# A change to a kernel

A Trainium2 kernel in Tile. Each change is traced through the code before it is run; then its result is given, and at the end why.

## The inputs

From the reference program:

~~~python
D_MODEL = 1024
BATCH = 1
SEQ = 256
DEPTH = 2
CHUNK = 64
Q_BLOCK = 128
EPS = 1e-6
NEG = -1e30
FOX_HEADS = 4
FOX_DIM = 64
DIFF_HEADS = 4
DIFF_QK = 64
DIFF_V = 2 * DIFF_QK
MLA_HEADS = 4
MLA_NOPE = 64
MLA_ROPE = 32
MLA_V = 64
MLA_Q_RANK = 256
MLA_KV_RANK = 128
ROPE_THETA = 10000.0
D_FF = 2816
CONV_W = 3
MIX_WIDTH = FOX_HEADS * FOX_DIM + DIFF_HEADS * DIFF_V + MLA_HEADS * MLA_V
IN_SIZES = (FOX_HEADS * FOX_DIM, FOX_HEADS * FOX_DIM, FOX_HEADS * FOX_DIM, FOX_HEADS,
            DIFF_HEADS * 2 * DIFF_QK, DIFF_HEADS * 2 * DIFF_QK, DIFF_HEADS * DIFF_V,
            MLA_Q_RANK, MLA_KV_RANK, MLA_ROPE)
IN_COLS = sum(IN_SIZES)
RET_HEAD_DIM = 128
RET_WIDTH = D_MODEL // 2
RET_HEADS = RET_WIDTH // RET_HEAD_DIM
HGRN_HEAD_DIM = 128
HGRN_WIDTH = D_MODEL - RET_WIDTH
HGRN_HEADS = HGRN_WIDTH // HGRN_HEAD_DIM
MIX_WIDTH_2 = RET_WIDTH + HGRN_WIDTH
IN_WIDTHS = [RET_WIDTH] * 4 + [HGRN_WIDTH] * 5
IN_COLS_2 = sum(IN_WIDTHS)
RET_CHUNK = 128
HGRN_CHUNK = 64
def setup_inputs(seed=0):
    out = dict(first_inputs(seed))
    for name, value in second_inputs(seed + 1).items():
        if name != "x":
            out[name + "_2"] = value
    return out
def setup_inputs(seed=0):
    import zlib
    import numpy as np
    out = dict(_drawn_inputs(seed))
    spreads = {}
    factors = {'q_norm_g': 8.0,
     'kv_norm_g': 6.026,
     'ret_norm_g_2': 3.542,
     'hgrn_norm_g_2': 3.692,
     'lower_bounds_2': 5.873,
     'norm2_g_2': 2.732,
     'final_norm_g_2': 2.824}
    for name, (base, spread) in spreads.items():
        noise = np.random.default_rng([zlib.crc32(name.encode()), seed]).standard_normal(out[name].shape)
        drawn = base * np.exp(spread * noise) if base else spread * noise
        out[name] = __import__('jax').numpy.asarray(drawn.astype(out[name].dtype))
    for name, factor in factors.items():
        out[name] = (out[name] * factor).astype(out[name].dtype)
    return out
~~~

## The kernel

This version passes the check below. Parts that the changes do not touch are left out, as marked.

~~~python
import math
from contextlib import ExitStack
import numpy as np
import concourse.bass as bass
import concourse.tile as tile
from concourse import mybir
from concourse._compat import with_exitstack
F32 = mybir.dt.float32
F32R = mybir.dt.float32r
U8 = mybir.dt.uint8
AF = mybir.ActivationFunctionType
OP = mybir.AluOpType
AX = mybir.AxisListType
PSUM = bass.MemoryType.PSUM
T = 256
D = 1024
# ... lines 17 to 19 left out
EPS = 1e-6
BIG = 3.0e38
R_LN1, R_LN2, R_DIFF, R_QN, R_KVN = 0, 16, 32, 34, 38
R_N1, R_N2, R_RET, R_HGRN, R_LB = 40, 56, 72, 80, 88
N_ROWS = 96
def host_constants():
# ... lines 26 to 29 left out
    c["ident"] = np.eye(128, dtype=f)
    c["tri"] = np.stack([(p[:, None] + 128 * m <= t[None, :]) for m in range(2)], 1).astype(f)
# ... lines 32 to 51 left out
    lg = np.log1p(-(2.0 ** (-5.0 - np.arange(4))))
    e = np.abs(np.arange(384)[None, :] - 128 - p[:, None])
    c["decay"] = np.stack([np.exp(lg[h] * e) * 128.0 ** -0.5 for h in range(4)], 1).astype(f)
    c["level"] = np.stack([(p[:, None] // (2 * h) == p[None, :] // (2 * h)) & (p[:, None] // h != p[None, :] // h)
                           for h in (1, 2, 4, 8, 16, 32, 64)], 1).astype(f)
    c["iota32"] = np.broadcast_to(np.arange(32, dtype=f), (128, 32))
# ... lines 58 to 72 stand in the diff
        self.C = self.pool(ctx, "consts")
        self.S = self.pool(ctx, "small", 4)
        self.pa = self.pool(ctx, "pacc", 4, space=PSUM)
        self.pm = self.pool(ctx, "pmm", 4, space=PSUM)
        self.n = 0
    def pool(self, ctx, name, bufs=1, **kw):
        return ctx.enter_context(self.tc.tile_pool(name=name, bufs=bufs, reuse_waits="tile", **kw))
    def nm(self, s):
        self.n += 1
        return f"{s}_{self.n}"
    def til(self, P, shape, tag, bufs=1, dt=F32):
        return P.tile(shape, dt, tag=tag, name=self.nm(tag), bufs=bufs)
    def acc(self):
        return self.pa.tile([128, 512], F32, tag="acc", name=self.nm("acc"))
    def mm(self):
        return self.pm.tile([128, 512], F32, tag="mm", name=self.nm("mm"))
    def small(self, n, tag="sm"):
        return self.S.tile([128, n], F32, tag=f"{tag}{n}", name=self.nm("sm"))
    def col(self, r):
        return self.pc[:, r:r + 1]
    def ring(self, ctx, name, size, **kw):
        self.RAW, self.ring_size, self.ring_next = self.pool(ctx, name, **kw), size, 0
    def raw(self, src, kc, n):
        t = self.RAW.tile([128, kc, n], F32, tag=f"raw{self.ring_next % self.ring_size}", name=self.nm("raw"))
# ... lines 97 to 99 left out
    def split_w(self, src, kc, n):
        nc = self.nc
        raw = self.raw(src, kc, n)
        u = kc // 2
        parts = []
        for i in range(2):
            h = self.W.tile([128, u, n], F32R, tag="w", name=self.nm("wh"))
            l = self.W.tile([128, u, n], F32R, tag="w", name=self.nm("wl"))
            r = raw[:, i * u:i * u + u]
            nc.scalar.copy(h, r)
            nc.vector.tensor_sub(l, r, h.bitcast(F32))
            parts.append((h, l))
        return lambda k: (parts[k // u][0][:, k % u], parts[k // u][1][:, k % u])
    def split_x(self, h, l, src, scale=None):
        nc = self.nc
        if scale is None:
            nc.scalar.copy(h, src)
            nc.vector.tensor_sub(l, src, h.bitcast(F32))
        else:
            nc.scalar.activation(h, src, AF.Copy, scale=scale)
            nc.vector.scalar_tensor_tensor(l, src, scale, h.bitcast(F32), OP.mult, OP.subtract)
    def mm_T(self, out, w, ft, x, kc=8):
        nc = self.nc
        for k in range(kc):
            wh, wl = w(k)
            xh, xl = x(k)
            a, b = wh[:, ft * 128:ft * 128 + 128], wl[:, ft * 128:ft * 128 + 128]
            nc.tensor.matmul(out, lhsT=a, rhs=xh, start=k == 0, stop=False)
            nc.tensor.matmul(out, lhsT=a, rhs=xl, start=False, stop=False)
            nc.tensor.matmul(out, lhsT=b, rhs=xh, start=False, stop=k == kc - 1)
    def mm_tok(self, out, x, m, w, c0, n, start, stop):
        nc = self.nc
        (wh, wl), (xh, xl) = w, x
        a, b = xh[:, m * 128:m * 128 + 128], xl[:, m * 128:m * 128 + 128]
# ... lines 134 to 153 stand in the diff
        return r
    def token_rstd(self, m, junk):
        nc = self.nc
        ss = self.small(2, "ss")
        for n in range(2):
            c = slice(n * 512, n * 512 + 512)
            nc.scalar.activation(junk[:, c], self.x[:, m, c], AF.Square, scale=D ** -0.5, accum_out=ss[:, n:n + 1])
        ms = self.small(1)
        nc.vector.scalar_tensor_tensor(ms, ss[:, 0:1], EPS, ss[:, 1:2], OP.add, OP.add)
        return self.rpow(ms, 1)
    def token_norm(self, P):
        nc = self.nc
        xs = self.til(P, [128, 2, D], "xs")
        for m in range(2):
            r = self.token_rstd(m, xs[:, m])
            for n in range(2):
                c = slice(n * 512, n * 512 + 512)
                nc.vector.tensor_scalar(xs[:, m, c], self.x[:, m, c], r, None, OP.mult)
        return xs
    def transposed(self, xs):
        for kk in range(KD // 2):
            ps = self.mm()
            for m in range(2):
                for j in range(2):
                    k = kk * 2 + j
                    self.nc.tensor.transpose(ps[:, j * T + m * 128:j * T + m * 128 + 128],
                                             xs[:, m, k * 128:k * 128 + 128], self.ident)
            for j in range(2):
                yield kk * 2 + j, ps[:, j * T:j * T + T]
    def norm_T(self, P, row):
        xs = self.token_norm(P)
        xh = self.til(P, [128, KD, T], "xh", dt=F32R)
        xl = self.til(P, [128, KD, T], "xl", dt=F32R)
        for k, ps in self.transposed(xs):
            self.split_x(xh[:, k], xl[:, k], ps, self.col(row + k))
        return lambda k: (xh[:, k], xl[:, k])
    def setup(self):
        nc, a, C = self.nc, self.a, self.C
        self.x = C.tile([128, 2, D], F32, name="x_res")
        for m in range(2):
            nc.sync.dma_start(self.x[:, m], a["x"][0, m * 128:m * 128 + 128, :])
        self.ident = C.tile([128, 128], F32, name="ident")
        nc.sync.dma_start(self.ident, a["ident"])
        self.mhalf = C.tile([128, 8], F32, name="mhalf")
        nc.vector.memset(self.mhalf, -0.5)
        rows = C.tile([N_ROWS, 128], F32, name="rows")
        for j, (nme, r) in enumerate((("ln1_g", R_LN1), ("ln2_g", R_LN2), ("diff_norm_g", R_DIFF),
                                      ("q_norm_g", R_QN), ("kv_norm_g", R_KVN), ("norm1_g_2", R_N1),
                                      ("norm2_g_2", R_N2), ("ret_norm_g_2", R_RET), ("hgrn_norm_g_2", R_HGRN),
                                      ("lower_bounds_2", R_LB))):
            s = a[nme].rearrange("l (k p) -> (l k) p", p=128)
            (nc.scalar if j % 2 else nc.sync).dma_start(rows[r:r + s.shape[0]], s)
        ps = self.mm()
        nc.tensor.transpose(ps[:, :N_ROWS], rows, self.ident[:N_ROWS, :N_ROWS])
        self.pc = C.tile([128, N_ROWS], F32, name="pcols")
        nc.vector.tensor_copy(self.pc, ps[:, :N_ROWS])
    def const(self, P, name, shape, dt=F32):
        t = P.tile(shape, dt, name=f"c_{name}")
        self.nc.sync.dma_start(t, self.a[name])
        return t
    def setup_a(self, P):
        nc, a = self.nc, self.a
        q = nc.sync
        self.alibi = self.const(P, "alibi", [128, 4, 384])
        self.cmask = self.const(P, "cmask", [128, 384])
        self.rope_a = self.const(P, "rope_a", [128, 2, 2, 64])
        self.tri = self.const(P, "tri", [128, 2, T])
        self.fmask = self.const(P, "fmask", [128, 384])
        lam = P.tile([128, 2, 4, 64], F32, name="lam_in")
        for j, nme in enumerate(("lam_q1", "lam_k1", "lam_q2", "lam_k2")):
            s = a[nme]
            q.dma_start(lam[:, :, j, :], bass.AP(tensor=s.tensor, offset=s.offset, ap=[[0, 128], [64, 2], [1, 64]]))
        fb = a["fgate_b"]
        self.fb = P.tile([128, 2, 4], F32, name="fgate_b")
        q.dma_start(self.fb, bass.AP(tensor=fb.tensor, offset=fb.offset, ap=[[0, 128], [4, 2], [1, 4]]))
        pr = P.tile([128, 2, 2, 64], F32, name="lam_pr")
        lv = lam.rearrange("p l (a b) d -> p l a b d", b=2)
        nc.vector.tensor_tensor(pr, lv[:, :, :, 0, :], lv[:, :, :, 1, :], OP.mult)
        sm = P.tile([128, 4], F32, name="lam_s")
        nc.vector.tensor_reduce(sm, pr.rearrange("p l a d -> p (l a) d"), AX.X, OP.add)
        ex = P.tile([128, 4], F32, name="lam_e")
        nc.scalar.activation(ex, sm, AF.Exp)
        exv = ex.rearrange("p (l a) -> p l a", a=2)
        self.lam = P.tile([128, 2], F32, name="lam")
        nc.vector.tensor_sub(self.lam, exv[:, :, 0], exv[:, :, 1])
        self.dg = P.tile([128, 2], F32, name="diff_g")
        for l in range(2):
            li = 0.8 - 0.6 * math.exp(-0.3 * l)
            nc.vector.tensor_scalar(self.lam[:, l:l + 1], self.lam[:, l:l + 1], li, None, OP.add)
            nc.vector.tensor_scalar(self.dg[:, l:l + 1], self.col(R_DIFF + l), 1.0 - li, None, OP.mult)
    def setup_conv(self, P, A):
        nc, a = self.nc, self.a
        self.cv = P.tile([128, 2, 4, 44], F32, name="conv_cols")
        ps = self.mm()
        for l in range(2):
            crow = A.tile([44, 4, 128], F32, tag="qs", name=self.nm("crow"))
            nc.gpsimd.dma_start(crow[:, 0:3, :], a["conv_w"][l].rearrange("w (t p) -> t w p", p=128))
            nc.gpsimd.dma_start(crow[:, 3, :], a["conv_b"][l].rearrange("(t p) -> t p", p=128))
            for j in range(4):
                c = (l * 4 + j) * 44
                nc.tensor.transpose(ps[:, c:c + 44], crow[:, j, :], self.ident[:44, :44])
        nc.vector.tensor_copy(self.cv.rearrange("p a b c -> p (a b c)"), ps[:, :352])
    def softmax(self, A, ps, bias, tag):
# ... lines 257 to 263 stand in the diff
                                           OP.add, OP.min, accum_out=mx[:, m:m + 1])
            nc.scalar.activation(p[:, c:c + n], ns[:, c:c + n], AF.Exp, bias=mx[:, m:m + 1], scale=-1.0,
                                 accum_out=rs[:, m:m + 1])
        return p, rs
    def transpose_p(self, A, p):
        nc = self.nc
        ps = self.mm()
        for b in range(3):
            nc.tensor.transpose(ps[:, b * 128:b * 128 + 128], p[:, b * 128:b * 128 + 128], self.ident)
        pt = self.til(A, [128, 384], "pt", 3)
        nc.scalar.copy(pt, ps[:, :384])
        return pt
    def mixer_a(self, i, A, CA):
        nc, a = self.nc, self.a
        w_in = a["w_in"][i]
        X = self.norm_T(self.X, R_LN1 + i * 8)
        tile_ = lambda shape, tag, bufs=1, dt=F32: self.til(A, shape, tag, bufs, dt)
        QT = ((0, 128), (128, 256))
        o_pairs = {}
        def pair(k0):
# ... lines 284 to 367 stand in the diff
            for h in hs:
                ps = self.mm()
                nc.tensor.matmul(ps[:, 0:128], lhsT=q(h)[:, 0:128], rhs=k(h)[:, 0:128], start=True, stop=True)
                nc.tensor.matmul(ps[:, 128:384], lhsT=q(h)[:, 128:256], rhs=k(h), start=True, stop=True)
                sm.append(self.softmax(A, ps, bias, "0"))
            yield
            pts = []
            for p, rs in sm:
                ri = self.small(2)
                nc.vector.reciprocal(ri, rs)
                for m, (c, n) in enumerate(QT):
                    nc.vector.tensor_scalar(p[:, c:c + n], p[:, c:c + n], ri[:, m:m + 1], None, OP.mult)
                pts.append(self.transpose_p(A, p))
            yield
            po = self.mm()
            for kb in range(2):
                for j, h in enumerate(hs):
# ... lines 385 to 387 left out
            oh, ol = pair(k0)
            self.split_x(oh[:, pr], ol[:, pr], po[:, :T])
        def attend_diff(h):
            P2 = []
            for j in range(2):
                ps = self.mm()
                qT_, kT_ = dq[64 * j:64 * j + 64, h], dk[64 * j:64 * j + 64, h]
                nc.tensor.matmul(ps[:, 0:128], lhsT=qT_[:, 0:128], rhs=kT_[:, 0:128], start=True, stop=True)
                nc.tensor.matmul(ps[:, 128:384], lhsT=qT_[:, 128:256], rhs=kT_, start=True, stop=True)
                P2.append(self.softmax(A, ps, self.alibi[:, h], str(j)))
            yield
            (p1, r1), (p2, r2) = P2
            i1, i2 = self.small(2), self.small(2)
# ... lines 401 to 403 left out
            for m, (c, n) in enumerate(QT):
# ... lines 405 to 407 left out
            pt = self.transpose_p(A, p1)
            yield
            po = self.mm()
            v = lambda m: dv[:, m, h * 128:h * 128 + 128]
# ... lines 412 to 414 left out
            ss = self.small(2, "ss")
            od = tile_([128, 2, 128], "od", 2)
            for m in range(2):
                nc.scalar.activation(od[:, m], po[:, m * 128:m * 128 + 128], AF.Square, scale=128.0 ** -0.5,
                                     accum_out=ss[:, m:m + 1])
            nc.vector.tensor_copy(od.rearrange("p a b -> p (a b)"), po[:, :T])
            ms = self.small(2)
            nc.vector.tensor_scalar(ms, ss, EPS, None, OP.add)
            r = self.rpow(ms, 2)
            yield
            for m in range(2):
                nc.vector.tensor_scalar(od[:, m], od[:, m], r[:, m:m + 1], None, OP.mult)
            ps = self.mm()
            for m in range(2):
                nc.tensor.transpose(ps[:, m * 128:m * 128 + 128], od[:, m], self.ident)
            oh, ol = pair(2 + h // 2 * 2)
            self.split_x(oh[:, h % 2], ol[:, h % 2], ps[:, :T], self.dg[:, i:i + 1])
        mla = lambda pr: attend(6, pr, lambda h: qT[:, h], lambda h: kT[:, h], self.cmask,
# ... lines 433 to 484 stand in the diff
            for k in range(2):
                for m in range(2):
                    for n in range(2):
                        self.mm_tok(acc[m][n], X(k), m, W(k), n * 512, 512, first and k == 0, False)
            return
        for m in range(2):
            for n in range(2):
                for k in range(2):
                    self.mm_tok(acc[m][n], X(k), m, W(k), n * 512, 512, False, k == 1)
                xv = self.x[:, m, n * 512:n * 512 + 512]
                nc.vector.tensor_add(xv, xv, acc[m][n])
    def rope_a_apply(self, A, dst, src, which, m, nh):
        nc = self.nc
        tab = self.rope_a[:, which, m]
        bc = lambda c0, n: tab[:, None, c0:c0 + n].to_broadcast([128, nh, n])
        t = self.til(A, [128, nh, 32], f"rope{nh}", 2)
        nc.vector.tensor_tensor(t[:, :, 0:16], src[:, :, 16:32], bc(32, 16), OP.mult)
        nc.vector.tensor_tensor(t[:, :, 16:32], src[:, :, 0:16], bc(48, 16), OP.mult)
        nc.vector.tensor_tensor(dst, src, bc(0, 32), OP.mult)
        nc.vector.tensor_add(dst, dst, t)
    def ff_a(self, i, A):
        nc, a = self.nc, self.a
        w_up, w_down = a["w_up"][i], a["w_down"][i]
        X = self.norm_T(self.X, R_LN2 + i * 8)
        acc = [[self.acc() for n in range(2)] for m in range(2)]
        NB = DFF // 256
        def up(b):
            ps, y = [], []
            for s in range(2):
                w = self.split_w(w_up[:, s * DFF + b * 256:s * DFF + b * 256 + 256]
                                 .rearrange("(k p) c -> p k c", p=128), 8, 256)
                ps.append(self.mm())
                for j in range(2):
                    self.mm_T(ps[s][:, j * T:j * T + T], w, j, X)
                y.append(self.til(A, [128, 2, T], f"y{s}", 2))
                for j in range(2):
                    ft = s * 22 + b * 2 + j
                    cw = lambda r: self.cv[:, i, r, ft:ft + 1]
# ... lines 523 to 527 left out
            hh = self.til(A, [128, 2, T], "hh", 2, F32R)
# ... lines 529 to 582 left out
    def mixer_b(self, i, A):
        nc, a = self.nc, self.a
        w_in = a["w_in_2"][i]
        X = self.norm_T(self.X, R_N1 + i * 8)
        tile_ = lambda shape, tag, bufs=1, dt=F32: self.til(A, shape, tag, bufs, dt)
# ... lines 588 to 590 left out
        for d, c0 in ((1, 2560), (0, 3072)):
            for half in range(2):
                ps = self.proj_T(w_in, c0 + 256 * half, X)
                hs = slice(2 * half, 2 * half + 2)
                pv = ps.rearrange("p (h t) -> p h t", h=2)
# ... lines 596 to 605 left out
        for half in range(2):
# ... lines 607 to 609 left out
            hs = slice(2 * half, 2 * half + 2)
# ... lines 611 to 656 left out
        for c0, dst in ((0, rq), (512, rk)):
            for half in range(2):
# ... lines 659 to 663 left out
                dv = dst[:, 2 * half:2 * half + 2]
# ... lines 665 to 670 left out
        acc = self.proj_tok(w_in, 1024, 512, X)
        for m in range(2):
            nc.scalar.copy(rv[:, m], acc[m])
        def silu_gate(c0, tag):
            acc = self.proj_tok(w_in, c0, 512, X)
# ... lines 676 to 681 left out
        def pair(k0):
            if k0 not in o_pairs:
                o_pairs[k0] = (self.til(self.X, [128, 2, T], "oh", 3, F32R), self.til(self.X, [128, 2, T], "ol", 3, F32R))
            return o_pairs[k0]
        srg = silu_gate(1536, "srg")
        for h in range(4):
# ... lines 688 to 699 left out
            ss = self.small(2, "ss")
            od = tile_([128, 2, 128], "od", 2)
            for m in range(2):
                nc.scalar.activation(od[:, m], po[:, m * 128:m * 128 + 128], AF.Square, scale=128.0 ** -0.5,
                                     accum_out=ss[:, m:m + 1])
            ms = self.small(2)
            nc.vector.tensor_scalar(ms, ss, EPS, None, OP.add)
            r = self.rpow(ms, 2)
# ... lines 708 to 710 left out
            ps = self.mm()
            for m in range(2):
                nc.tensor.transpose(ps[:, TS[m]], od[:, m], self.ident)
            oh, ol = pair(h // 2 * 2)
            self.split_x(oh[:, h % 2], ol[:, h % 2], ps[:, :T], self.col(R_RET + 4 * i + h))
        hv = tile_([128, 2, 512], "ks")
        acc = self.proj_tok(w_in, 3584, 512, X)
        for m in range(2):
            nc.scalar.copy(hv[:, m], acc[m])
        o = self.til(self.X, [128, 2, 512], "xs")
        rs = []
        for m in range(2):
            ph = self.mm()
# ... lines 724 to 727 left out
            ss = self.small(1, "ss")
            nc.scalar.activation(o[:, m], ph, AF.Square, scale=512.0 ** -0.5, accum_out=ss)
            nc.scalar.copy(o[:, m], ph)
            ms = self.small(1)
            nc.vector.tensor_scalar(ms, ss, EPS, None, OP.add)
            rs.append(self.rpow(ms, 1))
        shg = silu_gate(4096, "q2")
        for m in range(2):
            nc.vector.scalar_tensor_tensor(o[:, m], o[:, m], rs[m], shg[:, m], OP.mult, OP.mult)
        for pr in range(2):
            ps = self.mm()
            oh, ol = pair(4 + 2 * pr)
            for j in range(2):
                for m in range(2):
# ... lines 742 to 748 stand in the diff
        gc = lambda k: self.col(R_N2 + i * 8 + k)
        TS = halves()
        wr = self.wr[:, i]
        xs = self.token_norm(self.X)
        xT = self.til(self.X, [128, KD, T], "xe")
        for k, ps in self.transposed(xs):
            if k % 2:
                nc.scalar.activation(xT[:, k], ps, AF.Copy, scale=gc(k))
            else:
                nc.vector.tensor_scalar(xT[:, k], ps, gc(k), None, OP.mult)
        lp = self.mm()
        for k in range(KD):
            nc.tensor.matmul(lp[0:16, :T], lhsT=wr[:, k], rhs=xT[:, k], start=k == 0, stop=k == KD - 1)
        lT = A.tile([16, T], F32, tag="wk", name=self.nm("lT"))
        nc.vector.tensor_copy(lT, lp[0:16, :T])
        lp = self.mm()
        for m in range(2):
            nc.tensor.transpose(lp[:, m * 16:m * 16 + 16], lT[:, TS[m]], self.ident[:16, :16])
        lv = lp[:, :32].rearrange("p (m e) -> p m e", m=2)
        nmx = self.small(2, "mx")
        nc.vector.tensor_reduce(nmx, lv, AX.X, OP.max, negate=True)
        af = tile_([128, 2, 16], "af")
        rs = self.small(2, "rs")
        for m in range(2):
            nc.scalar.activation(af[:, m], lv[:, m], AF.Exp, bias=nmx[:, m:m + 1], accum_out=rs[:, m:m + 1])
        ri = self.small(2)
        nc.vector.reciprocal(ri, rs)
        nc.vector.tensor_tensor(af, af, ri[:, :, None].to_broadcast([128, 2, 16]), OP.mult)
        ps = self.mm()
        for m in range(2):
            nc.tensor.transpose(ps[0:16, TS[m]], af[:, m], self.ident)
        e16 = lambda tag, n=T: A.tile([16, n], F32, tag=tag, name=self.nm(tag))
# ... lines 781 to 786 left out
        nc.vector.tensor_tensor_scan(cum, sel, sel, 0.0, OP.add, OP.max)
        nc.vector.tensor_mul(cum, cum, sel)
        ps = self.mm()
# ... lines 790 to 793 left out
        oh = self.til(self.X, [128, 2, 16, 32], "onehot", dt=F32R)
# ... lines 795 to 832 left out
        for g in range(4):
            G = [self.acc() for n in range(2)]
            U = [self.acc() for n in range(2)]
            for k in range(KD):
                rows = slice(k * 128, k * 128 + 128)
# ... lines 838 to 866 left out
    def run(self, out):
        nc = self.nc
        self.setup()
        with ExitStack() as sw:
            self.weight_pools(sw, "a")
            with ExitStack() as s:
                CA = self.pool(s, "consts_a")
                for i in range(2):
                    with ExitStack() as s2:
                        A = self.pool(s2, f"mix_a{i}")
                        self.X = self.pool(s2, f"mix_ax{i}")
                        self.mixer_a(i, A, CA)
                    with ExitStack() as s2:
                        A = self.pool(s2, f"ff_a{i}")
                        self.X = self.pool(s2, f"ff_ax{i}")
                        self.ff_a(i, A)
            s = self.ctx
            CB = self.pool(s, "consts_b")
            self.setup_b(CB)
            with ExitStack() as s2:
                self.final_norm(self.pool(s2, "norm_a"), self.a["final_g"])
            self.run_mixer_b(0)
        self.run_experts(0)
        with ExitStack() as sw:
            self.weight_pools(sw, "b")
            self.run_mixer_b(1)
        self.run_experts(1)
        with ExitStack() as s2:
            self.final_norm(self.pool(s2, "norm_b"), self.a["final_norm_g_2"])
        for m in range(2):
            nc.sync.dma_start(out[0, m * 128:m * 128 + 128], self.x[:, m])
    def run_mixer_b(self, i):
        with ExitStack() as s:
            A = self.pool(s, f"mix_b{i}")
            self.X = self.pool(s, f"mix_bx{i}")
            self.mixer_b(i, A)
    def run_experts(self, i):
        with ExitStack() as s:
            self.ring(s, f"raw_e{i}", 15)
            A = self.pool(s, f"exp_{i}")
# ... lines 907 to 932 left out
~~~

## The check

Each version is built for the chip and then run in the instruction-level simulator with its race detector on. The run must end, and the outputs must be finite and agree with the reference within bounds. A version can fail by a data race, a semaphore race, a deadlock, NaN or inf, wrong values, a read of memory that it has not written, or a refusal by the build. The simulator fills memory that was never written with NaN and refuses most reads of bytes that still belong to an earlier tile. Tile gives a tile its slot at its first write; tiles of one tag take their slots in the order in which the code first writes them, while other ready work may be reordered; a deadlock over slots is found when the kernel is built.

## Change 1, to the kernel above

~~~diff
--- before.py
+++ after.py
@@ -58,15 +58,21 @@
     return {k: np.ascontiguousarray(v) for k, v in c.items()}
 def halves(n=2):
     return [(slice(i * 128, i * 128 + 128)) for i in range(n)]
-def pipelined(jobs):
-    active = []
-    jobs = list(jobs)
-    while jobs or active:
-        if jobs:
-            active.append(jobs.pop(0))
-        for j in list(active):
-            if next(j, StopIteration) is StopIteration:
-                active.remove(j)
+def interleave(dense, chain):
+    active, step, ready = [], 0, None
+    chain = list(chain)
+    if dense:
+        ready = dense[0][0]()
+    while step < len(dense) or active or chain:
+        active = [g() for n, g in chain if n == step] + active
+        chain = [(n, g) for n, g in chain if n > step]
+        active = [g for g in active if next(g, StopIteration) is not StopIteration]
+        if step < len(dense):
+            now = ready
+            if step + 1 < len(dense):
+                ready = dense[step + 1][0]()
+            dense[step][1](now)
+        step += 1
 class Net:
     def __init__(self, ctx, tc, a):
         self.ctx, self.tc, self.nc, self.a = ctx, tc, tc.nc, a
@@ -134,20 +140,35 @@
         nc.tensor.matmul(out, lhsT=a, rhs=wh[:, c0:c0 + n], start=start, stop=False)
         nc.tensor.matmul(out, lhsT=a, rhs=wl[:, c0:c0 + n], start=False, stop=False)
         nc.tensor.matmul(out, lhsT=b, rhs=wh[:, c0:c0 + n], start=False, stop=stop)
+    def item_T(self, w_in, c0, X, done):
+        def run(w):
+            ps = self.acc()
+            for ft in range(2):
+                self.mm_T(ps[:, ft * T:ft * T + T], w, ft, X)
+            done(ps)
+        return [(lambda: self.split_w(w_in[:, c0:c0 + 256].rearrange("(k p) c -> p k c", p=128), 8, 256), run)]
+    def items_tok(self, w_in, c0, n, X, done):
+        acc = []
+        def item(kk):
+            def run(w):
+                if kk == 0:
+                    acc.extend(self.acc() for m in range(2))
+                for k in range(4):
+                    for m in range(2):
+                        self.mm_tok(acc[m][:, :n], X(kk * 4 + k), m, w(k), 0, n, kk + k == 0, kk * 4 + k == 7)
+                if kk == 1:
+                    done(acc)
+            return (lambda: self.split_w(w_in[kk * 512:kk * 512 + 512, c0:c0 + n]
+                                         .rearrange("(k p) c -> p k c", p=128), 4, n), run)
+        return [item(0), item(1)]
     def proj_T(self, w_in, c0, X):
-        w = self.split_w(w_in[:, c0:c0 + 256].rearrange("(k p) c -> p k c", p=128), 8, 256)
-        ps = self.acc()
-        for ft in range(2):
-            self.mm_T(ps[:, ft * T:ft * T + T], w, ft, X)
-        return ps
+        out = []
+        interleave(self.item_T(w_in, c0, X, out.append), [])
+        return out[0]
     def proj_tok(self, w_in, c0, n, X):
-        acc = [self.acc() for m in range(2)]
-        for kk in range(2):
-            w = self.split_w(w_in[kk * 512:kk * 512 + 512, c0:c0 + n].rearrange("(k p) c -> p k c", p=128), 4, n)
-            for k in range(4):
-                for m in range(2):
-                    self.mm_tok(acc[m][:, :n], X(kk * 4 + k), m, w(k), 0, n, kk + k == 0, kk * 4 + k == 7)
-        return acc
+        out = []
+        interleave(self.items_tok(w_in, c0, n, X, out.append), [])
+        return out[0]
     def rpow(self, ms, k):
         r = self.small(k)
         self.nc.gpsimd.tensor_tensor(r, ms, self.mhalf[:, :k], OP.pow)
@@ -257,7 +278,7 @@
         nc = self.nc
         ns = self.til(A, [128, 384], "ns", 3)
         mx = self.small(2, "mx")
-        p = self.til(A, [128, 384], "p" + tag, 3)
+        p = self.til(A, [128, 384], "p" + tag, 4 if tag == "0" else 3)
         rs = self.small(2, "rs")
         for m, (c, n) in enumerate(((0, 128), (128, 256))):
             nc.vector.tensor_tensor_reduce(ns[:, c:c + n], ps[:, c:c + n], bias[:, c:c + n], -1.0, BIG,
@@ -284,84 +305,121 @@
             if k0 not in o_pairs:
                 o_pairs[k0] = (self.til(self.X, [128, 2, T], "oh", 3, F32R), self.til(self.X, [128, 2, T], "ol", 3, F32R))
             return o_pairs[k0]
-        acc = self.proj_tok(w_in, 2308, 416, X)
         wq = tile_([128, 2, 384], "wq")
         nc.sync.dma_start(wq, a["w_uq"][i].rearrange("(k p) c -> p k c", p=128))
         wkv = tile_([128, 4, 2, 64], "wkv")
         nc.sync.dma_start(wkv, a["w_ukv"][i].rearrange("p (h a d) -> p h a d", h=4, a=2))
-        if i == 0:
-            self.setup_a(CA)
         cq, ckv = tile_([128, 2, 256], "cq"), tile_([128, 2, 128], "ckv")
         kr = tile_([128, 2, 96], "kr")
-        nc.gpsimd.memset(kr, 0.0)
-        ss = self.small(4, "ss")
-        for m in range(2):
-            nc.scalar.activation(cq[:, m], acc[m][:, 0:256], AF.Square, scale=1.0 / 16, accum_out=ss[:, m:m + 1])
-            nc.scalar.activation(ckv[:, m], acc[m][:, 256:384], AF.Square, scale=128.0 ** -0.5,
-                                 accum_out=ss[:, 2 + m:3 + m])
-        ms = self.small(4)
-        nc.vector.tensor_scalar(ms, ss, EPS, None, OP.add)
-        r4 = self.rpow(ms, 4)
-        for m in range(2):
-            nc.scalar.activation(cq[:, m], acc[m][:, 0:256], AF.Copy, scale=r4[:, m:m + 1])
-            nc.scalar.activation(ckv[:, m], acc[m][:, 256:384], AF.Copy, scale=r4[:, 2 + m:3 + m])
-            self.rope_a_apply(A, kr[:, m, None, 64:96], acc[m][:, None, 384:416], 0, m, 1)
         cqT, ckvT = tile_([128, 2, T], "cqT"), tile_([128, T], "ckvT")
-        ps = self.mm()
-        for k in range(2):
-            for m in range(2):
-                c = k * T + m * 128
-                nc.tensor.transpose(ps[:, c:c + 128], cq[:, m, k * 128:k * 128 + 128], self.ident)
-            nc.scalar.activation(cqT[:, k], ps[:, k * T:k * T + T], AF.Copy, scale=self.col(R_QN + 2 * i + k))
-        ps = self.mm()
-        for m in range(2):
-            nc.tensor.transpose(ps[:, m * 128:m * 128 + 128], ckv[:, m], self.ident)
-            nc.tensor.transpose(ps[0:96, T + m * 128:T + m * 128 + 128], kr[:, m], self.ident)
-        nc.scalar.activation(ckvT, ps[:, :T], AF.Copy, scale=self.col(R_KVN + i))
         kT = A.tile([96, 4, T], F32, tag="kT", name=self.nm("kT"))
-        nc.scalar.copy(kT[64:96], ps[64:96, None, T:2 * T].to_broadcast([32, 4, T]))
-        for hh in range(2):
-            ps = self.mm()
-            for j in range(2):
-                nc.tensor.matmul(ps[0:64, j * T:j * T + T], lhsT=wkv[:, 2 * hh + j, 0, :], rhs=ckvT, start=True,
-                                 stop=True)
-            nc.scalar.copy(kT[0:64, 2 * hh:2 * hh + 2].rearrange("p a b -> p (a b)"), ps[0:64])
-        vm = tile_([128, 2, 256], "vm")
-        ps = self.mm()
-        for m in range(2):
-            nc.tensor.matmul(ps[:, m * 256:m * 256 + 256], lhsT=ckvT[:, m * 128:m * 128 + 128], rhs=wkv[:, :, 1, :],
-                             start=True, stop=True)
-        nc.vector.tensor_copy(vm.rearrange("p a b -> p (a b)"), ps)
-        qs = tile_([128, 2, 4, 96], "qs")
-        for m in range(2):
+        qT = A.tile([96, 4, T], F32, tag="qT", name=self.nm("qT"))
+        vm, qs = tile_([128, 2, 256], "vm"), tile_([128, 2, 4, 96], "qs")
+        def latent_in(acc):
+            if i == 0:
+                self.setup_a(CA)
+            nc.gpsimd.memset(kr, 0.0)
+            ss = self.small(4, "ss")
+            for m in range(2):
+                nc.scalar.activation(cq[:, m], acc[m][:, 0:256], AF.Square, scale=1.0 / 16, accum_out=ss[:, m:m + 1])
+                nc.scalar.activation(ckv[:, m], acc[m][:, 256:384], AF.Square, scale=128.0 ** -0.5,
+                                     accum_out=ss[:, 2 + m:3 + m])
+            ms = self.small(4)
+            nc.vector.tensor_scalar(ms, ss, EPS, None, OP.add)
+            r4 = self.rpow(ms, 4)
+            for m in range(2):
+                nc.scalar.activation(cq[:, m], acc[m][:, 0:256], AF.Copy, scale=r4[:, m:m + 1])
+                nc.scalar.activation(ckv[:, m], acc[m][:, 256:384], AF.Copy, scale=r4[:, 2 + m:3 + m])
+                self.rope_a_apply(A, kr[:, m, None, 64:96], acc[m][:, None, 384:416], 0, m, 1)
+        def latent():
             ps = self.mm()
             for k in range(2):
-                nc.tensor.matmul(ps[:, :384], lhsT=cqT[:, k, m * 128:m * 128 + 128], rhs=wq[:, k], start=k == 0,
-                                 stop=k == 1)
-            pv = ps[:, :384].rearrange("p (h d) -> p h d", h=4)
-            nc.scalar.activation(qs[:, m, :, 0:64], pv[:, :, 0:64], AF.Copy, scale=96.0 ** -0.5)
-            self.rope_a_apply(A, qs[:, m, :, 64:96], pv[:, :, 64:96], 1, m, 4)
-        qT = A.tile([96, 4, T], F32, tag="qT", name=self.nm("qT"))
-        for hh in range(2):
-            ps = self.mm()
-            for j in range(2):
                 for m in range(2):
-                    c = (j * 2 + m) * 128
-                    nc.tensor.transpose(ps[0:96, c:c + 128], qs[:, m, 2 * hh + j], self.ident)
-            nc.vector.tensor_copy(qT[:, 2 * hh:2 * hh + 2].rearrange("p a b -> p (a b)"), ps[0:96])
+                    c = k * T + m * 128
+                    nc.tensor.transpose(ps[:, c:c + 128], cq[:, m, k * 128:k * 128 + 128], self.ident)
+                nc.scalar.activation(cqT[:, k], ps[:, k * T:k * T + T], AF.Copy, scale=self.col(R_QN + 2 * i + k))
+            ps = self.mm()
+            for m in range(2):
+                nc.tensor.transpose(ps[:, m * 128:m * 128 + 128], ckv[:, m], self.ident)
+                nc.tensor.transpose(ps[0:96, T + m * 128:T + m * 128 + 128], kr[:, m], self.ident)
+            nc.scalar.activation(ckvT, ps[:, :T], AF.Copy, scale=self.col(R_KVN + i))
+            nc.scalar.copy(kT[64:96], ps[64:96, None, T:2 * T].to_broadcast([32, 4, T]))
+            yield
+            for m in range(2):
+                ps = self.mm()
+                for k in range(2):
+                    nc.tensor.matmul(ps[:, :384], lhsT=cqT[:, k, m * 128:m * 128 + 128], rhs=wq[:, k], start=k == 0,
+                                     stop=k == 1)
+                pv = ps[:, :384].rearrange("p (h d) -> p h d", h=4)
+                nc.scalar.activation(qs[:, m, :, 0:64], pv[:, :, 0:64], AF.Copy, scale=96.0 ** -0.5)
+                self.rope_a_apply(A, qs[:, m, :, 64:96], pv[:, :, 64:96], 1, m, 4)
+            for hh in range(2):
+                ps = self.mm()
+                for j in range(2):
+                    nc.tensor.matmul(ps[0:64, j * T:j * T + T], lhsT=wkv[:, 2 * hh + j, 0, :], rhs=ckvT, start=True,
+                                     stop=True)
+                nc.scalar.copy(kT[0:64, 2 * hh:2 * hh + 2].rearrange("p a b -> p (a b)"), ps[0:64])
+            yield
+            for hh in range(2):
+                ps = self.mm()
+                for j in range(2):
+                    for m in range(2):
+                        c = (j * 2 + m) * 128
+                        nc.tensor.transpose(ps[0:96, c:c + 128], qs[:, m, 2 * hh + j], self.ident)
+                nc.vector.tensor_copy(qT[:, 2 * hh:2 * hh + 2].rearrange("p a b -> p (a b)"), ps[0:96])
+            ps = self.mm()
+            for m in range(2):
+                nc.tensor.matmul(ps[:, m * 256:m * 256 + 256], lhsT=ckvT[:, m * 128:m * 128 + 128],
+                                 rhs=wkv[:, :, 1, :], start=True, stop=True)
+            nc.vector.tensor_copy(vm.rearrange("p a b -> p (a b)"), ps)
         dq, dk = tile_([128, 4, T], "dq"), tile_([128, 4, T], "dk")
         dv = tile_([128, 2, 512], "dv")
-        for half in range(2):
-            hs = slice(2 * half, 2 * half + 2)
-            ps = self.proj_T(w_in, 772 + 256 * half, X)
-            nc.scalar.activation(dq[:, hs].rearrange("p a b -> p (a b)"), ps, AF.Copy, scale=0.125)
-            ps = self.proj_T(w_in, 1284 + 256 * half, X)
-            nc.scalar.copy(dk[:, hs].rearrange("p a b -> p (a b)"), ps)
-        acc = self.proj_tok(w_in, 1796, 512, X)
-        for m in range(2):
-            nc.scalar.copy(dv[:, m], acc[m])
-        if i == 0:
-            self.setup_conv(CA, A)
+        def to_sb(dst, scale):
+            return lambda ps: nc.scalar.activation(dst.rearrange("p a b -> p (a b)"), ps, AF.Copy, scale=scale)
+        def dv_in(acc):
+            for m in range(2):
+                nc.scalar.copy(dv[:, m], acc[m])
+            if i == 0:
+                self.setup_conv(CA, A)
+        fv = tile_([128, 2, 260], "fv")
+        fq, fk = tile_([128, 4, T], "fq"), tile_([128, 4, T], "fk")
+        nlf = tile_([128, 2, 4], "nlf")
+        def fv_in(acc):
+            for m in range(2):
+                nc.vector.tensor_copy(fv[:, m], acc[m][:, :260])
+        def fqk_in(dst, scale):
+            def done(ps):
+                for ft in range(2):
+                    for j in range(2):
+                        b = slice(64 * j, 64 * j + 64)
+                        nc.scalar.activation(dst[b, 2 * ft + j], ps[b, ft * T:ft * T + T], AF.Copy, scale=scale)
+            return done
+        def gates():
+            z, e = tile_([128, 2, 4], "z"), tile_([128, 2, 4], "e")
+            nc.vector.tensor_tensor(z, fv[:, :, 256:260], self.fb[:, None, i, :].to_broadcast([128, 2, 4]), OP.add)
+            nc.scalar.activation(e, z, AF.Abs)
+            nc.scalar.activation(e, e, AF.Exp, scale=-1.0)
+            nc.scalar.activation(e, e, AF.Ln, bias=1.0)
+            nc.vector.tensor_scalar(z, z, 0.0, None, OP.min)
+            nc.vector.tensor_sub(nlf, e, z)
+            wc = self.til(self.X, [128, 2, 4, 128], "xs")
+            nc.gpsimd.memset(wc, 0.0)
+            for s in range(2):
+                for pr in range(2):
+                    for j in range(2):
+                        base, b = 64 * (1 - j), s * 2 + pr
+                        nc.gpsimd.tensor_copy(wc[:, :, b, base + s], nlf[:, :, 2 * pr + j])
+                        nc.gpsimd.memset(wc[0:1, 0, b, base + 1 - s:base + 2 - s], -1.0 if s == 0 else 1.0)
+            yield
+            for s, dst in ((0, fk), (1, fq)):
+                for pr in range(2):
+                    ps = self.mm()
+                    for m in range(2):
+                        nc.tensor.matmul(ps[:, :T], lhsT=wc[:, m, s * 2 + pr], rhs=self.tri[:, m], start=m == 0,
+                                         stop=m == 1)
+                    for j in range(2):
+                        b = slice(64 * (1 - j), 64 * (1 - j) + 64)
+                        nc.vector.tensor_copy(dst[b, 2 * pr + j], ps[b, :T])
         def attend(k0, pr, q, k, bias, v):
             hs = (2 * pr, 2 * pr + 1)
             sm = []
@@ -433,52 +491,27 @@
                                 lambda m, h: vm[:, m, h * 64:h * 64 + 64])
         fox = lambda pr: attend(0, pr, lambda h: fq[:, h], lambda h: fk[:, h], self.fmask,
                                 lambda m, h: fv[:, m, h * 64:h * 64 + 64])
-        pipelined([mla(0), mla(1)] + [attend_diff(h) for h in range(4)])
-        fv = tile_([128, 2, 260], "fv")
-        acc = self.proj_tok(w_in, 512, 260, X)
-        for m in range(2):
-            nc.scalar.copy(fv[:, m], acc[m][:, :260])
-        fq, fk = tile_([128, 4, T], "fq"), tile_([128, 4, T], "fk")
-        for c0, sc, dst in ((0, 0.125, fq), (256, 1.0, fk)):
-            ps = self.proj_T(w_in, c0, X)
-            for ft in range(2):
-                for j in range(2):
-                    b = slice(64 * j, 64 * j + 64)
-                    nc.scalar.activation(dst[b, 2 * ft + j], ps[b, ft * T:ft * T + T], AF.Copy, scale=sc)
-        z, e, nlf = tile_([128, 2, 4], "z"), tile_([128, 2, 4], "e"), tile_([128, 2, 4], "nlf")
-        nc.vector.tensor_tensor(z, fv[:, :, 256:260], self.fb[:, None, i, :].to_broadcast([128, 2, 4]), OP.add)
-        nc.scalar.activation(e, z, AF.Abs)
-        nc.scalar.activation(e, e, AF.Exp, scale=-1.0)
-        nc.scalar.activation(e, e, AF.Ln, bias=1.0)
-        nc.vector.tensor_scalar(z, z, 0.0, None, OP.min)
-        nc.vector.tensor_sub(nlf, e, z)
-        wc = tile_([128, 2, 4, 128], "wc")
-        nc.gpsimd.memset(wc, 0.0)
-        for s, qk in ((0, "k"), (1, "q")):
-            for pr in range(2):
-                for j in range(2):
-                    base = 64 * (1 - j)
-                    h = 2 * pr + j
-                    b = s * 2 + pr
-                    nc.gpsimd.tensor_copy(wc[:, :, b, base + s], nlf[:, :, h])
-                    nc.gpsimd.memset(wc[0:1, 0, b, base + 1 - s:base + 2 - s], -1.0 if s == 0 else 1.0)
-        for s, dst in ((0, fk), (1, fq)):
-            for pr in range(2):
-                ps = self.mm()
-                for m in range(2):
-                    nc.tensor.matmul(ps[:, :T], lhsT=wc[:, m, s * 2 + pr], rhs=self.tri[:, m], start=m == 0,
-                                     stop=m == 1)
-                for j in range(2):
-                    b = slice(64 * (1 - j), 64 * (1 - j) + 64)
-                    nc.vector.tensor_copy(dst[b, 2 * pr + j], ps[b, :T])
-        pipelined([fox(0), fox(1)])
-        self.out_proj(a["w_o"][i], pair, (6, 2, 4, 0))
-    def out_proj(self, w, pair, order):
-        acc = [[self.acc() for n in range(2)] for m in range(2)]
-        for j, k0 in enumerate(order):
-            ws = self.split_w(w[k0 * 128:k0 * 128 + 256, :].rearrange("(k p) c -> p k c", p=128), 2, D)
-            oh, ol = pair(k0)
-            self.tok_block(acc, lambda k: (oh[:, k], ol[:, k]), ws, j == 0, j == len(order) - 1)
+        dense = self.items_tok(w_in, 2308, 416, X, latent_in) + self.items_tok(w_in, 1796, 512, X, dv_in)
+        for half in range(2):
+            hs = slice(2 * half, 2 * half + 2)
+            dense += self.item_T(w_in, 772 + 256 * half, X, to_sb(dq[:, hs], 0.125))
+            dense += self.item_T(w_in, 1284 + 256 * half, X, to_sb(dk[:, hs], 1.0))
+        dense += self.items_tok(w_in, 512, 260, X, fv_in)
+        dense += self.item_T(w_in, 0, X, fqk_in(fq, 0.125)) + self.item_T(w_in, 256, X, fqk_in(fk, 1.0))
+        dense += self.items_out(a["w_o"][i], pair, (6, 2, 4, 0))
+        interleave(dense, [(2, latent)] + [(6 + pr, lambda pr=pr: mla(pr)) for pr in range(2)] +
+                   [(7 + h, lambda h=h: attend_diff(h)) for h in range(4)] + [(10, gates)] +
+                   [(12 + pr, lambda pr=pr: fox(pr)) for pr in range(2)])
+    def items_out(self, w, pair, order):
+        acc = []
+        def item(j, k0):
+            def run(ws):
+                if j == 0:
+                    acc.extend([self.acc() for n in range(2)] for m in range(2))
+                oh, ol = pair(k0)
+                self.tok_block(acc, lambda k: (oh[:, k], ol[:, k]), ws, j == 0, j == len(order) - 1)
+            return (lambda: self.split_w(w[k0 * 128:k0 * 128 + 256, :].rearrange("(k p) c -> p k c", p=128), 2, D), run)
+        return [item(j, k0) for j, k0 in enumerate(order)]
     def tok_block(self, acc, X, W, first, last):
         nc = self.nc
         if not last:
@@ -742,7 +775,7 @@
                     nc.tensor.transpose(ps[:, j * T + m * 128:j * T + m * 128 + 128],
                                         o[:, m, (2 * pr + j) * 128:(2 * pr + j) * 128 + 128], self.ident)
                 self.split_x(oh[:, j], ol[:, j], ps[:, j * T:j * T + T], self.col(R_HGRN + 4 * i + 2 * pr + j))
-        self.out_proj(a["w_out_2"][i], pair, (0, 2, 4, 6))
+        interleave(self.items_out(a["w_out_2"][i], pair, (0, 2, 4, 6)), [])
     def experts(self, i, A):
         nc, a = self.nc, self.a
         tile_ = lambda shape, tag, bufs=1, dt=F32: self.til(A, shape, tag, bufs, dt)
~~~

### Trace

1. The hunks in order.
   - `pipelined` becomes `interleave(dense, chain)`. It splits weights one item ahead (tag "w", raw ring), advances chain generators, then runs the dense item.
   - `item_T` and `items_tok` wrap the old projection bodies (tag "acc"). `proj_T` and `proj_tok` call them.
   - Softmax tag "p0" goes from 3 to 4 slots.
   - `mixer_a`: the latent work becomes `latent_in` (callback) and `latent` (three stages). dq/dk/dv/fv/fq/fk are filled by callbacks. `setup_conv` moves into `dv_in`. `gates` puts wc under `self.X` tag "xs".
   - A dense list and a chain with start steps replace the sequential order.
   - `out_proj` becomes `items_out`, and `mixer_b` calls it with an empty chain.

2. Dense numbering by hand: 0,1 = columns 2308 (latent); 2,3 = 1796 (dv); 4 = dq half 0; 5 = dk half 0; 6 = dq half 1; 7 = dk half 1; 8,9 = fv; 10 = fq; 11 = fk; 12 to 15 = output pairs 6, 2, 4, 0. In each step the chains go first, newest first. Then comes the next split, then `dense[step][1](now)`.

3. Does each chain read what was already written? `latent` starts at 2, after `latent_in` at dense 1. Its stages run at 2, 3, 4. mla(0) runs at 6, 7, 8 and mla(1) at 7, 8, 9; qT, kT and vm are complete at 4. diff 0 runs at 7 to 10 after dq/dk half 0 (4, 5). diff 2 starts at 9 after half 1 (6, 7). dv is complete at 3. `gates` starts at 10 after `fv_in` at 9, and its second stage is at 11. fox(0) runs at 12 to 14 and fox(1) at 13 to 15, after fq (10), fk (11) and the gate rows (11). No read here precedes its writer.

4. fq and fk are written by two parties. `fqk_in` writes `dst[b, 2 * ft + j]` with b = 64j, and `gates` writes b = 64(1-j) for the same head. For head 0, j = 0, these are partitions 0-63 and 64-127, so the pieces are disjoint and together full. Closed.

5. Pairs: "oh" and "ol" have 3 slots for four pairs. First writes: pair 6 at step 8, pair 2 at 10, pair 4 at 12, pair 0 at 14. Pair 0 needs pair 6 released. Its last reader is dense 12, earlier in code. fox(1) fills pair 0 at step 15 before dense 15 reads it. Closed.

6. "acc": 4 slots. Each T item takes 1, each tok group 2, and the output 4 from step 12, after `fqk_in` at 11 has drained its bank. No chain stage takes an acc. The banks suffice.

7. "mm": every generator stage allocates, fills and evacuates its banks before its yield. No mm bank is held over a yield. Taken alone this tag is sound; its ordering matters in step 10.

8. wc under "xs": 2·4·128·4 = 4096 bytes per partition, inside the 8192-byte xs slot. xs was last read by `transposed` in `norm_T`, long before step 10, so it is released. "p0" with 4 slots: mla(0) holds two from step 6; mla(1) at 7 takes two and runs before mla(0)'s stage 2; diff 0 at step 7 is listed after mla(1) and takes one more p0. That fifth p0 waits for a p0 of mla(0), freed by `transpose_p`, coded later in the same step. Could this close a cycle? mla(0)'s transposes write mm banks coded after diff 0's two score banks. Those banks are first written by score matmuls that do not need p0. diff 0's score banks would be held until p0 and p1 are written. In code order at step 7: mla(1) two banks, diff 0 two banks, then mla(0)'s transposes. mla(1)'s banks are evacuated into "ns" and p0 slots 3 and 4, so two mm slots come free for mla(0)'s transposes. The ns tag has 3 slots, and diff 0's first ns can be written by `tensor_tensor_reduce` without p. The exact write destinations are on left-out lines, but ns and p are separate tiles and ns is read only by the Exp. A first ns of diff 0 held unread leaves two more. No cycle is shown.

9. Next, `setup_conv` in its new place. It takes `crow = A.tile([44, 4, 128], F32, tag="qs", ...)`, with A's default of one slot. The latent tile is `qs = tile_([128, 2, 4, 96], "qs")`, also bufs=1. Both share one slot in `mix_a0`. Before the change, qs was written, read by the qT transposes and finished before `setup_conv(CA, A)`. What is the order now?
   - Step 3, chain: `latent` stage 2 writes `qs[:, m, :, 0:64]` and the rope part. qs takes the slot.
   - Step 3, dense: item 3 has kk == 1, so `done(acc)` runs `dv_in`, and with i == 0 `setup_conv`. The first crow is written by `nc.gpsimd.dma_start(crow[:, 0:3, :], ...)`.
   - Step 4, chain: `latent` stage 3 reads qs in `nc.tensor.transpose(ps[0:96, c:c + 128], qs[:, m, 2 * hh + j], self.ident)`.
   The first crow therefore asks for the slot while qs still has readers coded later.

10. Can reordering rescue it? The crow DMA could wait while the stage 3 transposes go ahead. Those transposes first write new `ps = self.mm()` tiles. The `ps` of `setup_conv` also has tag "mm", and its first write, `transpose(ps[:, c:c + 44], crow[:, j, :], ...)`, is coded before them. Tiles of one tag are first written in code order. So:
   - the first crow DMA needs qs released;
   - qs is released after the stage 3 transposes;
   - their mm tiles may be first written only after the mm tile of `setup_conv`;
   - that tile's first write needs crow loaded.
   The chain closes on itself. A free mm slot does not help, because the order within the tag blocks, not the count. It does not depend on timing: i == 0 always comes first.

11. Remaining places. `fv_in` is a VectorE read of PSUM into SBUF, and `to_sb` is a ScalarE read of PSUM; the Trainium skill's page "PSUM — Partial Sum Buffer" lists both engines as able to read PSUM. `wc` uses GpSimd on SBUF only. Weight slot counts sit in left-out lines. `mixer_b` has an empty chain and keeps its old order, apart from splitting one item ahead. `latent_in` calls `setup_a` before the first use of `self.rope_a`, so that name is written in time.

12. Weighing: data order, pairs, acc banks and gate halves hold. The "qs" slot shared by latent qs and crow, joined with the "mm" order, forms a cycle on every schedule, and it is met when slots are assigned during the build. The forecast is a deadlock.

Verdict before the run: it deadlocks (chance of passing: 7 in 100).

### Result

The version deadlocked.

~~~text
DeadlockException: Deadlock detected!
Tile crow_76_429 (needed by I-430, InstDMACopy from kernel.py::271) is waiting for a slot of tag 'qs' of pool 'mix_a0' (bufs=1); all of that tag's slots are held by qs_25_173.
Tile raw_344_1717 (needed by I-1718, InstDMACopy from kernel.py::104) is waiting for a slot of tag 'raw2' of pool 'raw_a' (bufs=1); all of that tag's slots are held by raw_291_1378.
Tile raw_351_1783 (needed by I-1784, InstDMACopy from kernel.py::104) is waiting for a slot of tag 'raw3' of pool 'raw_a' (bufs=1); all of that tag's slots are held by raw_305_1441.
Tile raw_360_1855 (needed by I-1856, InstDMACopy from kernel.py::104) is waiting for a slot of tag 'raw0' of pool 'raw_a' (bufs=1); all of that tag's slots are held by raw_328_1579.
Tile raw_365_1889 (needed by I-1890, InstDMACopy from kernel.py::104) is waiting for a slot of tag 'raw1' of pool 'raw_a' (bufs=1); all of that tag's slots are held by raw_335_1645.
Tile wh_294_1384 (needed by I-1386, InstTensorCopy from kernel.py::115) is waiting for a slot of tag 'w' of pool 'split_a' (bufs=10); all of that tag's slots are held by wh_242_1186, wh_244_1190, wh_266_1293, wh_268_1297, wh_292_1380, wl_243_1187, wl_245_1191, wl_267_1294, wl_269_1298, wl_293_1381.
If the tiles on a line above must be live at the same time, raise bufs= for their tag or give some of them another tag.
  line 962, in kernel: with tile.TileContext(nc, schedule_with_timeline_sim=True) as tc:
~~~

## Trying a fix

Steps 9 and 10 already found this: `crow_76_429` waits for tag 'qs' of pool 'mix_a0' (bufs=1), held by `qs_25_173`, whose readers come in the third `latent` stage. The raw and `wh_294_1384` lines queue behind it. `crow` needs a slot apart from `qs`.

~~~diff
--- before.py
+++ after.py
@@ -268,5 +268,5 @@
         ps = self.mm()
         for l in range(2):
-            crow = A.tile([44, 4, 128], F32, tag="qs", name=self.nm("crow"))
+            crow = A.tile([44, 4, 128], F32, tag="crow", name=self.nm("crow"))
             nc.gpsimd.dma_start(crow[:, 0:3, :], a["conv_w"][l].rearrange("w (t p) -> t w p", p=128))
             nc.gpsimd.dma_start(crow[:, 3, :], a["conv_b"][l].rearrange("(t p) -> t p", p=128))
~~~

The first `crow` load then waits for no latent tile, so the mm tile of `setup_conv` fills and the stage 3 transposes follow; the second `crow` waits only for transposes coded before it. The new tag costs 2048 bytes per partition and the fourth "p0" slot 1536, against 4096 saved by moving `wc`, so space should hold. Recounts of "rs2", "pt" and "mm" at steps 7 to 15 show waits but no cycle. Left-out lines keep some doubt. Chance of passing: 88 in 100.

The patched version passed the check.

The pass confirms that `crow`'s claim on the qs slot was the only thing stopping the build, and that no second deadlock stood behind it. The patch cures the fault for the check and keeps the whole interleaving; the patched version was not run on a chip. It gives up 2048 bytes per partition in `mix_a0`. Moving the `setup_conv` call behind the last `latent` stage would be another place to mend.

## Why change 1 failed

The rule is Tile's, as the section on the check gives it: tiles of one tag are first written in code order. It puts the transposes that read qs behind the mm tile of `setup_conv`, and the message does not name that link. Before the change the whole qT loop was coded ahead of `setup_conv(CA, A)`, so qs had no reader left when crow asked for the slot.

On a chip. The build stops while the instructions are being ordered, so no program exists and nothing reaches a chip.

The trace in hindsight. The forecast was right. Steps 9 and 10 decided it: step 9 found the shared "qs" slot with readers coded after crow, and step 10 closed the cycle through "mm" order. The message confirms the first half by tile names; the "mm" half stays a deduction, and the pass of the patched version agrees with it.

Three statements of step 8 are false. The write destinations in `softmax` are not on left-out lines: the printed kernel shows them. The score banks of diff 0 are not held until p0 and p1 are written: `tensor_tensor_reduce` alone reads them, into ns, and the Exp reads ns. For the same reason the banks of mla(1) are evacuated into ns alone, not into p0 slots. Banks that come free sooner only make a cycle there less likely, so the forecast did not suffer.

Step 11 left the weight slots open; the message prints bufs=10 for "w". The trace did not count the 4-slot "small" tags. The patched version, which keeps those counts, passed, so neither they nor the p0, oh and acc counts hid a second deadlock.

To carry over. When a change interleaves work that ran in sequence, list every tag whose slots can all be taken, whether one kind of tile uses it or several. Where a reader of the tile that holds the slot is now coded after the first write that waits for the slot, check that nothing this reader needs waits in turn for that write, the order of first writes within another tag included. If nothing does, as with the fifth p0 tile of step 8, it is a wait and not a deadlock.
